# A change to a kernel

A Trainium2 kernel in Tile for eight cores. Each change is traced through the code before it is run; then its result is given, and at the end why.

## The inputs

From the reference program:

~~~python
D_MODEL = 1024
BATCH = 1
SEQ = 256
DEPTH = 2
ATT_HEADS = 8
ATT_HEAD_DIM = 64
ATT_WIDTH = ATT_HEADS * ATT_HEAD_DIM
Q_BLOCK = 128
SSM_GROUP = 16
SSM_WIDTH = D_MODEL // 2
SSM_GROUPS = SSM_WIDTH // SSM_GROUP
SSM_STATE = 64
DT_MIN = 1e-3
DT_MAX = 1e-1
D_FF = 256 * ((8 * D_MODEL // 3 + 255) // 256)
N_EXPERTS = 8
TOP_K = 2
N_DENSE = (DEPTH + 1) // 2
N_MOE = DEPTH // 2
N_IN = 3 * ATT_WIDTH + ATT_HEADS + SSM_WIDTH + 2 * D_MODEL
EPS = 1e-6
kernel_name = 'fox_s5_gated_hybrid_moe_block'
~~~

## The kernel

This version passes the check below. Parts that the changes do not touch are left out, as marked.

~~~python
from concourse import mybir
import concourse.bass as bass
AX = ("core_a", "core_b", "hbm")
BF = mybir.dt.bfloat16
F32 = mybir.dt.float32
HF = mybir.dt.float16
ACT = mybir.ActivationFunctionType
OP = mybir.AluOpType
AXL = mybir.AxisListType
G8 = [list(range(8))]
PI = 3.141592653589793
MAGIC = 12582912.0
# ... lines 13 to 23 left out
class K:
    pass
def kernel(tc, ins, outs):
    nc = tc.nc
    pid = nc.partition_id()
# ... lines 29 to 31 left out
def body(tc, nc, ins, outs, pid, cst, wk, wt, pp):
    V, S, P, T, D = nc.vector, nc.scalar, nc.gpsimd, nc.tensor, nc.sync
# ... lines 34 to 36 left out
    def t(pool, shape, dt, name, tag=None, bufs=None):
        uid[0] += 1
        kw = {}
        if bufs is not None:
            kw["bufs"] = bufs
        return pool.tile(shape, dt, name=f"{name}_{uid[0]}", tag=tag or name, **kw)
    def ps_small(shape, dt=F32):
        return t(pp, shape, dt, "pss", "pss", 2)
    def ps_big(shape, dt=F32):
        cyc[0] += 1
        if moe[0] or cyc[0] % 6 >= 4:
            return t(pp, shape, dt, "psb", "psb", 2)
        return t(pp, shape, dt, "psa", "psa", 4)
    def bcast(out, inp, **kw):
        sizes = kw.pop("sizes", None)
        with tc.collective(replica_groups=G8, shared_outs=[out], sems=1) as cc:
            (recv,) = cc.sems
# ... lines 54 to 63 stand in the diff
                a = a[:, 0]
            P.tensor_copy(a[:, 0:1], gate[0])
            gate[0] = None
        return tile
    def load_ada(l, a):
        w = W([128, 8, 256], "wa")
        D.dma_start(out=w[:], in_=ins["w_ada"][l, :, bass.ds(pid * 256 + a * 2048, 256)].rearrange("(p k) f -> p k f", k=8))
        return w
# ... lines 72 to 85 stand in the diff
        D.dma_start(out=m.glu[:], in_=ins["w_glu"][l].rearrange("(p g) n -> p g n", g=4))
        m.prj = W([128, 16, 128], "wprj")
        D.dma_start(out=m.prj[:, 0:4], in_=ins["w_proj_att"][l].rearrange("(p g) n -> p g n", g=4))
        D.dma_start(out=m.prj[:, 4:8], in_=ins["w_proj_ssm"][l].rearrange("(p g) n -> p g n", g=4))
# ... lines 90 to 96 stand in the diff
    S.dma_start(out=lamr[0:4, :], in_=ins["lam_re"][:, :, :].rearrange("l (c g) p -> (l c) (g p)", c=2))
# ... lines 98 to 107 stand in the diff
    NM = 69
# ... lines 109 to 114 stand in the diff
    P.dma_start(out=craw[:, :, 1], in_=ins["c_im"].rearrange("l g h p -> (g h) l p"))
    P.dma_start(out=bst[:, 0], in_=ins["b_re"].rearrange("l (c g) p h -> (g p) (l c) h", c=2))
    P.dma_start(out=bst[:, 1], in_=ins["b_im"].rearrange("l (c g) p h -> (g p) (l c) h", c=2))
    onesn = t(cst, [128, 128], BF, "onesn")
# ... lines 119 to 124 stand in the diff
    x_own = t(cst, [128, 2, 128], BF, "x_own")
    P.dma_start(out=x_own[:], in_=ins["x"][0, :, bass.ds(pid * 128, 128)].rearrange("(i p) d -> p i d", p=128))
    tri = t(cst, [128, 384], BF, "tri")
    P.memset(tri[:], 1.0)
    P.affine_select(out=tri[:], in_=tri[:], pattern=[[1, 384]], compare_op=OP.is_ge, fill=0.0, base=-128, channel_multiplier=-1)
# ... lines 130 to 146 stand in the diff
        P.dma_start(out=gv[:, 4], in_=ins["g_final"].rearrange("(p k) -> p k", k=8))
        P.dma_start(out=brow[:, 1], in_=ins["b_ada"][1].rearrange("(a r f) -> r a f", a=3, r=8)[bass.ds(pid, 1)])
# ... lines 149 to 181 stand in the diff
        V.tensor_copy(o[:], pt[:, part, :])
        return o
    def scale(pt, part, g, name):
# ... lines 185 to 205 stand in the diff
            sl = slice(2 * j, 2 * j + 2)
            V.tensor_tensor(sq[:, sl], xT[:, sl], xT[:, sl], op=OP.mult)
        S.activation(sq[:, 6:8], xT[:, 6:8], ACT.Square)
        r = K()
        if not cols_only:
            pm = ps_small([128, 256])
# ... lines 212 to 230 stand in the diff
    def s5_setup():
        pl = ps_small([128, 12], BF)
        T.transpose(pl[:, 0:8], lamr[:], ident[:8, :8])
        ldr = t(wk, [4, 2, 64], BF, "ldr")
        V.tensor_copy(ldr[:], ldt[:].unsqueeze(2).to_broadcast([4, 2, 64]))
        T.transpose(pl[:, 8:12], ldr[:].rearrange("p a b -> p (a b)"), ident[:4, :4])
        lam = t(cst, [128, 12], F32, "lam")
        V.tensor_copy(lam[:], pl[:])
        lr, li, ld = lam[:, 0:4], lam[:, 4:8], lam[:, 8:12]
        m = K()
        def s(name, shape=(128, 4)):
            return t(wk, list(shape), F32, "s5_" + name)[:]
        dt, ang, lrd = s("dt"), s("ang"), s("lrd")
# ... lines 244 to 250 stand in the diff
        def reduce_angle(out, a, n):
            V.tensor_scalar(n, a, 1.0 / (2 * PI), MAGIC, op0=OP.mult, op1=OP.add)
# ... lines 253 to 259 stand in the diff
        sh3 = (128, 4, NM)
# ... lines 261 to 273 stand in the diff
        m.r4 = t(cst, [128, 4, 2, 64], F32, "r4")
        P.tensor_copy(m.r4[:], mg[:, :, 4:5].unsqueeze(2).to_broadcast([128, 4, 2, 64]))
        P.memset(m.r4[:, :, :, 0:1], 0.0)
        n1, den, d2, kre, kim, t1, t2 = s("n1"), s("den"), s("d2"), s("kre"), s("kim"), s("t1"), s("t2")
        a1, b1 = are[:, :, 1], aim[:, :, 1]
        V.tensor_tensor(den, lr, lr, op=OP.mult)
        V.tensor_tensor(d2, li, li, op=OP.mult)
        V.tensor_tensor(den, den, d2, op=OP.add)
        V.reciprocal(den, den)
        V.tensor_scalar(n1, a1, 1.0, None, op0=OP.subtract)
        V.tensor_tensor(kre, n1, lr, op=OP.mult)
        V.tensor_tensor(t1, b1, li, op=OP.mult)
        V.tensor_tensor(kim, b1, lr, op=OP.mult)
        V.tensor_tensor(t2, n1, li, op=OP.mult)
        V.tensor_tensor(kre, kre, t1, op=OP.add)
        V.tensor_tensor(kim, kim, t2, op=OP.subtract)
        V.tensor_tensor(kre, kre, den, op=OP.mult)
        V.tensor_tensor(kim, kim, den, op=OP.mult)
# ... lines 292 to 294 left out
        def bc(v):
            return v.unsqueeze(2).to_broadcast(list(sb))
        V.tensor_tensor(bbr, br, bc(kre), op=OP.mult)
        P.tensor_tensor(bt1, bi, bc(kim), op=OP.mult)
        V.tensor_tensor(bbi, bi, bc(kre), op=OP.mult)
        P.tensor_tensor(bt2, br, bc(kim), op=OP.mult)
        V.tensor_tensor(bbr, bbr, bt1, op=OP.subtract)
        V.tensor_tensor(bbi, bbi, bt2, op=OP.add)
        m.bb = (bbr, bbi)
        dup = t(wk, [64, 4, 2, 64], BF, "dup")
        V.tensor_copy(dup[:], craw[:].rearrange("p l i s -> p (l i) s").unsqueeze(2).to_broadcast([64, 4, 2, 64]))
        pc = ps_small([128, 2, 2, 2, 2, 16], BF)
        for n in range(4):
            T.transpose(pc[:, n // 2, n % 2].rearrange("p a b c -> p (a b c)"), dup[:, n].rearrange("p a b -> p (a b)"), ident[:64, :64])
        m.ct = t(cst, [128, 2, 2, 2, 16], F32, "ct")
        for g in range(2):
# ... lines 311 to 317 stand in the diff
        are, aim = (v[:, cs_] for v in m0.a)
        bbr, bbi = (v[:, cs_] for v in m0.bb)
# ... lines 320 to 335 stand in the diff
            for c in range(2):
                for g in range(2):
                    rw = slice(g * 64, g * 64 + 64)
                    o = (2 * c + g) * 16
                    (V if g else P).tensor_tensor(dst[rw, c, 0, :, o:o + 16], q[0][rw, c], q[1][rw, c], op=OP.subtract)
                    if flip:
                        V.scalar_tensor_tensor(dst[rw, c, 1, :, o:o + 16], q[2][rw, c], -1.0, q[3][rw, c], op0=OP.mult, op1=OP.subtract)
                    else:
                        V.tensor_tensor(dst[rw, c, 1, :, o:o + 16], q[2][rw, c], q[3][rw, c], op=OP.add)
        cmul(bbr, bbi, 4, bw, False)
        cmul(ct[:, l, 0], ct[:, l, 1], 5, m.cA, True)
        m.bT = t(cst, [64, 2, 2, 4, 128], BF, f"bT{l}")
        for c in range(2):
# ... lines 349 to 355 stand in the diff
            n = 0
            for c in range(2):
                for i in range(2):
                    mm(pk[:, j, :], bw[:, c, i, j, :], m.cA[:, c, i, 0, :], n == 0, n == 3)
                    n += 1
        m.kT = t(cst, [64, 4, 64], BF, f"kT{l}")
        V.tensor_copy(m.kT[:], pk[:])
        m.dg = t(cst, [64, 64], BF, f"dg{l}")
        dk = t(wk, [64, 1], F32, "dk")
        V.tensor_copy(dk[:], dsk[:, l:l + 1])
        V.tensor_scalar(m.dg[:], ident[:64, :64], dk[:], None, op0=OP.mult)
        m.hb = t(cst, [128, 4], F32, f"hb{l}")
        V.tensor_scalar(m.hb[:], bgl[:, l], 0.5, None, op0=OP.mult)
# ... lines 369 to 376 stand in the diff
        mm(pu[:], zr[:, 0:128], r.std[:], False, True)
        uq = t(wk, [128, 256], HF, "uq")
        V.tensor_tensor(uq[:], pu[:], r.b[:], op=OP.mult)
        u, qs = uq[0:64], uq[64:128]
        pv = ps_big([128, 2, 65])
# ... lines 382 to 399 stand in the diff
        V.tensor_tensor(nl[:], nl[:], ab[:], op=OP.add)
        lb = t(wk, [128, 2, 2, 128], HF, "lb", "lb", 1)
        hi = t(wk, [128, 2], HF, "nlhi")
        V.tensor_copy(hi[:], nl[:])
        V.tensor_copy(lb[:, 0], hi[:].unsqueeze(2).to_broadcast([128, 2, 128]))
        V.tensor_tensor(lb[:, 1], nl[:].unsqueeze(2).to_broadcast([128, 2, 128]), lb[:, 0], op=OP.subtract)
        v = t(wk, [128, 2, 64], HF, "v")
        for i in range(2):
            S.activation(v[:, i], pv[:, i, 0:64], ACT.Copy, scale=r.c[:, i:i + 1])
        pk = ps_big([128, 256])
        hq = slice(64, 128)
        for k in range(8):
            mm(pk[hq], wA[:, k, 128:192], X[:, k, :], k == 0, False)
        mm(pk[hq], zr[:, 128:192], r.std[:], False, True)
        ks = t(wk, [128, 256], HF, "ks")
        V.scalar_tensor_tensor(ks[hq], pk[hq], 0.125, r.b[hq], op0=OP.mult, op1=OP.mult)
        ks = ks[hq]
        pV = ps_big([128, 2, 2, 64])
# ... lines 418 to 421 left out
        cosb = s5.cos[:, :, 5:NM].unsqueeze(2).to_broadcast([128, 2, 2, 64])
        sinb = s5.sin[:, :, 5:NM].unsqueeze(2).to_broadcast([128, 2, 2, 64])
        m1 = t(wk, [128, 2, 2, 64], F32, "sm1")
        m2 = t(wk, [128, 2, 2, 64], F32, "sm2")
        V.tensor_tensor(m1[:], pV[:], cosb, op=OP.mult)
        V.tensor_tensor(m2[:], pV[:], sinb, op=OP.mult)
        bt = t(wk, [128, 2, 2, 64], F32, "sbt")
        V.tensor_tensor(bt[:, :, 0], m1[:, :, 0], m2[:, :, 1], op=OP.add)
        V.tensor_tensor(bt[:, :, 1], m1[:, :, 1], m2[:, :, 0], op=OP.subtract)
        w = t(wk, [128, 2, 2, 64], F32, "sw")
        fl = "p c i s -> p (c i s)"
        V.tensor_tensor_scan(w[:].rearrange(fl), s5.r4[:].rearrange(fl), bt[:].rearrange(fl), 0.0, OP.mult, OP.add)
        V.tensor_tensor(m1[:], w[:], cosb, op=OP.mult)
        V.tensor_tensor(m2[:], w[:], sinb, op=OP.mult)
        V.tensor_tensor(Sx[:, :, 0, 1:64], m1[:, :, 0, 0:63], m2[:, :, 1, 0:63], op=OP.subtract)
        V.tensor_tensor(Sx[:, :, 1, 1:64], m1[:, :, 1, 0:63], m2[:, :, 0, 0:63], op=OP.add)
        py = ps_big([64, 256])
        for j in range(4):
            o = py[:, j::4]
            mm(o, s5.dg[:], u[:, j::4], True, False)
            for jj in range(j + 1):
# ... lines 443 to 449 stand in the diff
        for i in range(2):
            nk = 128 * (i + 1)
            pS = ps_big([128, 256])
            n = 0
            for s_ in range(2):
                for j in range(i + 1):
                    mm(pS[:, 0:nk], lb[:, s_, j, :], tri[:, 128 - 128 * j:128 - 128 * j + nk], n == 0, False)
                    n += 1
            mm(pS[:, 0:nk], ident[:], negm[:, 0:256] if i else negm[:, 128:256], False, False)
            mm(pS[:, 0:nk], qs[:, i * 128:(i + 1) * 128], ks[:, 0:nk], False, True)
            mx = t(wk, [128, 1], F32, "mx", "mx", 2)
            V.tensor_reduce(mx[:], pS[:, 0:nk], axis=AXL.X, op=OP.max, negate=True)
            pr = t(wk, [128, 256], HF, "pr", "pr", 2)
            rs = t(wk, [128, 1], F32, "rs", "rs", 2)
            S.activation(pr[:, 0:nk], pS[:, 0:nk], ACT.Exp, bias=mx[:], accum_out=rs[:])
            V.reciprocal(rs[:], rs[:])
            dr = t(wk, [128, 128], HF, "dr", "dr", 2)
            V.tensor_scalar(dr[:], ident[:], rs[:], None, op0=OP.mult)
            pms.append((pr, dr))
        for j in range(2):
            ptr = ps_big([128, 256])
            for i in range(j, 2):
                mm(ptr[:, i * 128:(i + 1) * 128], pms[i][0][:, j * 128:(j + 1) * 128], pms[i][1][:], True, True)
            (V.tensor_copy if j else S.copy)(pT[:, j, j * 128:256], ptr[:, j * 128:256])
        po = ps_big([64, 256])
        mm(po[:], v[:, 0, :], pT[:, 0, :], True, False)
        mm(po[:, 128:256], v[:, 1, :], pT[:, 1, 128:256], False, True)
        S.copy(ot[:], po[:])
        att = t(wk, [128, 4, 256], HF, "att", "att", 1)
# ... lines 479 to 501 stand in the diff
            mm(pa[:], wm.prj[:, g, :], att[:, g, :], g == 0, g == 3)
        m1 = t(wk, [128, 256], F32, "mx1", "sm1")
        V.scalar_tensor_tensor(m1[:], gt[0][:], 1.0, pa[:], op0=OP.add, op1=OP.mult)
        y4 = t(wk, [128, 4, 256], HF, "y4", "y4", 1)
        for m in range(4):
            pz = ps_big([128, 256])
# ... lines 508 to 522 stand in the diff
    AG8 = dict(repeat="R (q g) f -> S (R q) g f", sizes=dict(g=8, q=16))
    x_r = t(cst, [128, 256], F32, "x_r")
# ... lines 525 to 564 stand in the diff
    z0 = mix_zrows(0, wm0, sh1)
    px = ps_big([128, 256], BF)
# ... lines 567 to 579 stand in the diff
        a, b = W([128, 5, 352], "wda"), W([128, 3, 352], "wdb")
        D.dma_start(out=a[:], in_=src[:, 0:5])
        D.dma_start(out=b[:], in_=src[:, 5:8])
        wd13.append([a[:, k] for k in range(5)] + [b[:, k] for k in range(3)])
# ... lines 584 to 606 stand in the diff
        pab = ps_big([128, 2, 256])
        for i in range(2):
            for k in range(8):
                mm(pab[:nf, i, :], wd13[i][k][:, j * 128:j * 128 + nf], xT[:, k, :], k == 0, False)
            mm(pab[:nf, i, :], zd[:, i, j * 128:j * 128 + nf], r.std[:], False, True)
# ... lines 612 to 635 stand in the diff
        for nm, ws in (("w1_moe", w1s), ("w3_moe", w3s)):
            w = W([128, 8, 256], nm)
            D.dma_start(out=w[:], in_=ins[nm][0, 0, :, b * 256:(b + 1) * 256].rearrange("(p k) f -> p k f", k=8))
            ws.append(w)
        w = W([128, 2, 1024], "w2_moe")
        D.dma_start(out=w[:], in_=ins["w2_moe"][0, 0, b * 256:(b + 1) * 256].rearrange("(k p) f -> p k f", p=128))
        w2s.append(w)
    gate[0] = xT[0:1, 0, 0:1]
    for b in range(2):
# ... lines 645 to 669 stand in the diff
    am = {}
    def moe_up(j):
        if j % 2 == 0 and j // 2 + 3 < NB:
            load_moe(j // 2 + 3)
        pab = ps_big([128, 2, 256])
        for i, ws in enumerate((w1s, w3s)):
# ... lines 676 to 682 stand in the diff
    def moe_down(j):
        for d in range(8):
            mm(acc[d // 2][:, d % 2, :], w2s[j // 2][:, j % 2, d * 128:(d + 1) * 128], am[j][:], j == 0 and d % 2 == 0, j == 21 and d % 2 == 1)
    moe_up(0)
    moe_up(1)
    pl = ps_small([128, 2, 8])
    for i in range(2):
        mm(pl[:, i, :], ones[0:1, :], brr[:], True, False)
# ... lines 691 to 694 left out
    gb = t(wk, [128, 2, 128], HF, "gb")
    pgb = ps_small([128, 256])
    for i in range(2):
        m8 = t(wk, [128, 8], F32, "m8")
        V.max(out=m8[:], in_=lg[:, i, :])
# ... lines 700 to 702 left out
        S.activation(ex[:], lg[:, i, :], ACT.Exp, bias=nm[:])
        gm = t(wk, [128, 8], F32, "gm")
        V.scalar_tensor_tensor(gm[:], lg[:, i, :], m8[:, 1:2], ex[:], op0=OP.is_ge, op1=OP.mult)
        sm = t(wk, [128, 1], F32, "smm")
        V.tensor_reduce(sm[:], gm[:], axis=AXL.X, op=OP.add)
        V.reciprocal(sm[:], sm[:])
        V.tensor_scalar(gm[:], gm[:], sm[:], None, op0=OP.mult)
# ... lines 710 to 726 stand in the diff
        obv = ob[:].rearrange("p (q k) -> p k q", k=8)
        for hh in range(2):
            po = ps_big([128, 4, 128])
            for k in range(4):
                kk = 4 * hh + k
                mm(po[:, k, :], xT[:, kk, i * 128:(i + 1) * 128], gdg[:, kk, :], True, True)
            if hh:
                V.tensor_scalar(obv[:, 4:8], po[:], r.c[:, i:i + 1], None, op0=OP.mult)
            else:
                S.activation(obv[:, 0:4], po[:], ACT.Copy, scale=r.c[:, i:i + 1])
        D.dma_start(out=outs[0][0, i * 128:(i + 1) * 128, :], in_=ob[:])
~~~

## The check

Each version is built for the chip and then run in the instruction-level simulator with its race detector on. The run must end, and the outputs must be finite and agree with the reference within bounds. A version can fail by a data race, a semaphore race, a deadlock, NaN or inf, wrong values, a read of memory that it has not written, or a refusal by the build. The simulator fills memory that was never written with NaN and refuses most reads of bytes that still belong to an earlier tile. Tile gives a tile its slot at its first write; tiles of one tag take their slots in the order in which the code first writes them, while other ready work may be reordered; a deadlock over slots is found when the kernel is built.

## Change 1, to the kernel above

~~~diff
--- before.py
+++ after.py
@@ -54,10 +54,30 @@
             n = cc.remote_dma_broadcast_einops(out, inp, remote_sem=recv, sizes=sizes, **kw)
             cc.wait_inc(recv, n, acquire=[out])
     def mm(out, lhsT, rhs, start, stop):
-        T.matmul(out, lhsT=lhsT, rhs=rhs, start=start, stop=stop)
+        return T.matmul(out, lhsT=lhsT, rhs=rhs, start=start, stop=stop)
+    def dep(later, earlier):
+        tc.add_manual_dep(later.ins, earlier.ins.name,
+                          mybir.DependencyInfo(mybir.DependencyClass.NoSync, mybir.DependencyReason.SCHED_ONLY),
+                          reason="keep this engine's order")
+    last_tanh = [None]
+    lnexp = [None]
+    def tanh(out, in_, **kw):
+        i = S.activation(out, in_, ACT.Tanh, **kw)
+        last_tanh[0] = i
+        return i
+    def load_lnexp(after):
+        p = S.preload_act_table_set("natural_log_exp_and_others")
+        dep(p, after)
+        lnexp[0] = p
+    def warm(after, n=8):
+        pd = ps_big([128, 512])
+        for j in range(n):
+            i = mm(pd[:, 0:384], ident[:], tri[:], True, True)
+            if j == 0:
+                dep(i, after)
     gate = [None]
     def W(shape, name):
-        tile = t(wt, shape, BF, name, "W4", 23)
+        tile = t(wt, shape, BF, name, "W4", 20)
         if gate[0] is not None:
             a = tile[0:1, 0]
             while len(a.shape) > 2:
@@ -72,14 +92,13 @@
     def load_mix(l):
         m = K()
         src = ins["w_in"][l].rearrange("(p k) f -> p k f", k=8)
-        m.A = W([128, 8, 256], "wA")
+        m.A = W([128, 8, 257], "wA")
         for i, base in enumerate((1544, 0, 512, 1024)):
             D.dma_start(out=m.A[:, :, i * 64:(i + 1) * 64], in_=src[:, :, bass.ds(pid * 64 + base, 64)])
+        D.dma_start(out=m.A[:, :, 256:257], in_=src[:, :, bass.ds(pid + 1536, 1)])
         m.G = W([128, 8, 256], "wG")
         for i, base in enumerate((2056, 3080)):
             D.dma_start(out=m.G[:, :, i * 128:(i + 1) * 128], in_=src[:, :, bass.ds(pid * 128 + base, 128)])
-        m.F = t(cst, [128, 8, 1], BF, f"wF{l}")
-        D.dma_start(out=m.F[:], in_=src[:, :, bass.ds(pid + 1536, 1)])
         return m
     def load_mix2(l, m):
         m.glu = W([128, 4, 512], "wglu")
@@ -90,7 +109,10 @@
         D.dma_start(out=m.prj[:, 8:16], in_=ins["w_out"][l].rearrange("(p g) n -> p g n", g=8))
     c_pk = t(cst, [128, 8], BF, "c_pk")
     S.dma_start(out=c_pk[:], in_=ins["c"][0, :].rearrange("(p k) -> p k", k=8))
+    brow = t(cst, [1, 2, 3, 256], BF, "brow")
+    S.dma_start(out=brow[:, 0], in_=ins["b_ada"][0].rearrange("(a r f) -> r a f", a=3, r=8)[bass.ds(pid, 1)])
     wa00 = load_ada(0, 0)
+    gv = t(cst, [128, 5, 8], BF, "gv")
     x_tok = W([128, 2, 1024], "x_tok")
     D.dma_start(out=x_tok[:], in_=ins["x"][0, :, :].rearrange("(i p) d -> p i d", p=128))
     lamr = t(cst, [8, 128], BF, "lamr")
@@ -98,10 +120,13 @@
     S.dma_start(out=lamr[4:8, :], in_=ins["lam_im"][:, :, :].rearrange("l (c g) p -> (l c) (g p)", c=2))
     ldt = t(cst, [4, 2], BF, "ldt")
     S.dma_start(out=ldt[:], in_=ins["log_dt"][:, :].rearrange("l (c g) -> (l c) g", c=2))
-    brow = t(cst, [1, 2, 3, 256], BF, "brow")
-    S.dma_start(out=brow[:, 0], in_=ins["b_ada"][0].rearrange("(a r f) -> r a f", a=3, r=8)[bass.ds(pid, 1)])
-    gv = t(cst, [128, 5, 8], BF, "gv")
     S.dma_start(out=gv[:, 0:2], in_=ins["g_mix"].rearrange("l (p k) -> p l k", k=8))
+    bfx = t(cst, [1, 2, 257], BF, "bfx")
+    V.memset(bfx[:], 0.0)
+    bgr = t(cst, [1, 2, 256], BF, "bgr")
+    S.dma_start(out=bfx[:, :, 256:257], in_=ins["b_forget"].rearrange("l o -> o l").unsqueeze(2))
+    S.dma_start(out=bgr[:].rearrange("o l (a p) -> o l a p", a=2),
+                in_=ins["b_gate"].rearrange("l (a r p) -> r l a p", a=2, r=8)[bass.ds(pid, 1)])
     ident = t(cst, [128, 128], BF, "ident")
     P.memset(ident[:], 1.0)
     P.affine_select(out=ident[:], in_=ident[:], pattern=[[-1, 128]], compare_op=OP.is_equal, fill=0.0, base=0, channel_multiplier=1)
@@ -109,6 +134,12 @@
     mult = t(cst, [128, NM], F32, "mult")
     P.iota(mult[:, 0:5], pattern=[[1, 5]], base=0, channel_multiplier=0, allow_small_or_imprecise_dtypes=True)
     P.iota(mult[:, 5:NM], pattern=[[4, 64]], base=0, channel_multiplier=0, allow_small_or_imprecise_dtypes=True)
+    bws, cAs = [], []
+    for l in range(2):
+        bws.append(t(cst, [128, 2, 2, 4, 64], BF, f"bw{l}"))
+        cAs.append(t(cst, [128, 2, 2, 5, 64], BF, f"cA{l}"))
+        V.memset(bws[l][:], 0.0)
+        V.memset(cAs[l][:], 0.0)
     bst = t(cst, [128, 2, 4, 16], BF, "bst")
     craw = t(cst, [64, 2, 2, 64], BF, "craw")
     P.dma_start(out=craw[:, :, 0], in_=ins["c_re"].rearrange("l g h p -> (g h) l p"))
@@ -119,6 +150,8 @@
     V.memset(onesn[:], 1.0 / 1024.0)
     ones = t(cst, [128, 128], BF, "ones")
     V.memset(ones[:], 1.0)
+    onef = t(cst, [1, 1], F32, "onef")
+    V.memset(onef[:], 1.0)
     eps = t(cst, [128, 1], F32, "eps")
     V.memset(eps[:], 1e-6)
     wm0 = load_mix(0)
@@ -130,17 +163,11 @@
     negm = t(cst, [128, 256], BF, "negm")
     P.memset(negm[:], 0.0)
     P.affine_select(out=negm[:], in_=negm[:], pattern=[[-1, 256]], compare_op=OP.is_ge, fill=-1e30, base=128, channel_multiplier=1)
-    bfr = t(cst, [1, 2], BF, "bfr")
-    bgr = t(cst, [1, 2, 256], BF, "bgr")
     dsk = t(cst, [64, 2], BF, "dsk")
     bgl = t(cst, [128, 2, 4], BF, "bgl")
     wrr = t(cst, [128, 8, 8], BF, "wrr")
     brr = t(cst, [1, 8], BF, "brr")
     def late_params():
-        P.dma_start(out=bfr[:], in_=ins["b_forget"].rearrange("l o -> o l"))
-        for l in range(2):
-            P.dma_start(out=bgr[:, l].rearrange("o (a p) -> o a p", a=2),
-                        in_=ins["b_gate"][l].rearrange("(a r p) -> r a p", a=2, r=8)[bass.ds(pid, 1)])
         P.dma_start(out=dsk[:], in_=ins["d_skip"].rearrange("l g h -> (g h) l"))
         P.dma_start(out=bgl[:], in_=ins["b_glu"].rearrange("l (p m) -> p l m", m=4))
         P.dma_start(out=gv[:, 2:4], in_=ins["g_ffn"].rearrange("l (p k) -> p l k", k=8))
@@ -149,33 +176,42 @@
         P.dma_start(out=wrr[:], in_=ins["w_router"][0].rearrange("(p k) e -> p k e", k=8))
         P.dma_start(out=brr[:], in_=ins["b_router"][0:1, :])
     th = t(wk, [128, 8], F32, "c_th")
-    S.activation(th[:], c_pk[:], ACT.Tanh, scale=0.5)
+    tanh(th[:], c_pk[:], scale=0.5)
     cs = t(wk, [128, 8], F32, "c_s")
     V.scalar_tensor_tensor(cs[:], th[:], 1.0, c_pk[:], op0=OP.add, op1=OP.mult)
     condT = t(cst, [128, 8], HF, "condT")
     V.tensor_scalar(condT[:], cs[:], 0.5, None, op0=OP.mult)
-    def ada(l, a, wa):
-        pa = ps_small([1, 256])
-        for k in range(8):
-            mm(pa[:], condT[:, k:k + 1], wa[:, k, :], k == 0, False)
-        mm(pa[:], ones[0:1, 0:1], brow[:, l, a, :], False, True)
-        mine = t(wk, [1, 256], HF, "ada_m")
-        V.tensor_copy(mine[:], pa[:])
-        row = t(wk, [1, 8, 256], HF, "ada_r", "ada_r", 2)
-        bcast(row[:], mine[:], repeat="R p f -> S p R f")
-        fl = row[:].rearrange("o r f -> o (r f)")
-        pt = ps_small([128, 2, 8])
-        for part in range(2):
+    def ada(l, was, a0, after=None):
+        n = len(was)
+        mine = t(wk, [1, n, 256], HF, "ada_m", "ada_m", 1)
+        for i, wa in enumerate(was):
+            pa = ps_small([1, 256])
             for k in range(8):
-                mm(pt[:, part, k:k + 1], fl[:, part * 1024 + k:(part + 1) * 1024:8], ones[0:1, 0:1], True, True)
-        return pt, fl
-    def own_gate(fl, part, l):
-        g = t(wk, [1, 128], HF, "ogr", "ogr", 1)
-        V.tensor_copy(g[:], fl[:, bass.ds(pid * 128 + part * 1024, 128)])
-        pg = ps_small([128, 1])
-        mm(pg[:], g[:], ones[0:1, 0:1], True, True)
+                m = mm(pa[:], condT[:, k:k + 1], wa[:, k, :], k == 0, False)
+                if after is not None:
+                    dep(m, after)
+                    after = None
+            mm(pa[:], ones[0:1, 0:1], brow[:, l, a0 + i, :], False, True)
+            (V.tensor_copy if i % 2 == 0 else S.copy)(mine[:, i], pa[:])
+        row = t(wk, [1, n, 8, 256], HF, "ada_r", "ada_r", 1)
+        bcast(row[:], mine[:], repeat="R p a f -> S p a R f")
+        fl = row[:].rearrange("o a r f -> o (a r f)")
+        if n == 1:
+            pt = ps_small([128, 2, 8])
+            for part in range(2):
+                for k in range(8):
+                    mm(pt[:, part, k:k + 1], fl[:, part * 1024 + k:(part + 1) * 1024:8], ones[0:1, 0:1], True, True)
+            return pt, fl
+        bounce = tc.dram_tile([n * 2048], HF, name=f"ada_d{l}")
+        P.dma_start(out=bounce[:].unsqueeze(0), in_=fl)
+        pt = t(cst, [128, 2 * n, 8], HF, f"ada_t{l}")
+        P.dma_start(out=pt[:], in_=bounce[:].rearrange("(a p k) -> p a k", p=128, k=8))
+        return pt, bounce
+    def own_gate(row, part, l):
+        g = t(cst, [128, 1], HF, f"ogr{l}_{part}")
+        P.dma_start(out=g[:], in_=row[bass.ds(pid * 128 + part * 1024, 128)].unsqueeze(1))
         o = t(cst, [128, 1], F32, f"og{l}_{part}")
-        V.tensor_scalar(o[:], pg[:], 0.5, None, op0=OP.mult)
+        V.tensor_scalar(o[:], g[:], 0.5, None, op0=OP.mult)
         return o
     def shift(pt, part, name):
         o = t(cst, [128, 8], HF, name)
@@ -185,21 +221,25 @@
         o = t(cst, [128, 8], F32, name)
         V.scalar_tensor_tensor(o[:], pt[:, part, :], 1.0, g, op0=OP.add, op1=OP.mult)
         return o
-    def zrow(out, sh, views, extra):
+    def zrow(out, sh, views, extra, after=None):
         n = views[0].shape[-1]
         pz = ps_small([1, n])
         for k in range(8):
-            mm(pz[:], sh[:, k:k + 1], views[k], k == 0, k == 7 and extra is None)
+            i = mm(pz[:], sh[:, k:k + 1], views[k], k == 0, k == 7 and extra is None)
+            if after is not None and k == 0:
+                dep(i, after)
         if extra is not None:
             mm(pz[:], ones[0:1, 0:1], extra, False, True)
         S.copy(out, pz[:])
-    def fold(tiles, A):
+    def fold(tiles, A, after=None):
         n = 0
         for views in tiles:
             for k in range(8):
-                e = (V, P)[n % 2]
+                e = P if n % 4 == 3 and after is None else V
                 n += 1
-                e.tensor_scalar(views[k].bitcast(HF), views[k], A[:, k:k + 1], None, op0=OP.mult)
+                i = e.tensor_scalar(views[k].bitcast(HF), views[k], A[:, k:k + 1], None, op0=OP.mult)
+                if after is not None:
+                    dep(i, after)
     def rms(xT, cols_only=False, rows_only=False):
         sq = t(wk, [128, 8, 256], BF, "sq", "sq", 1)
         for j in range(3):
@@ -212,19 +252,28 @@
             for k in range(8):
                 mm(pm[:], onesn[:], sq[:, k, :], k == 0, k == 7)
             ln = t(wk, [128, 256], F32, "rln", "y2")
-            S.activation(ln[:], pm[:], ACT.Ln, bias=eps[:])
+            i = S.activation(ln[:], pm[:], ACT.Ln, bias=eps[:])
+            if lnexp[0] is not None:
+                dep(i, lnexp[0])
             r.b = t(wk, [128, 256], F32, "rb", "rb", 2)
             S.activation(r.b[:], ln[:], ACT.Exp, scale=-0.5)
             r.std = t(wk, [1, 256], HF, "rstd", "rstd", 2)
             S.activation(r.std[:], ln[0:1], ACT.Exp, scale=0.5)
-        if rows_only:
+            if not rows_only:
+                pc = ps_small([128, 2])
+                for i in range(2):
+                    mm(pc[:, i:i + 1], r.b[0:1, i * 128:(i + 1) * 128], onef[:], True, True)
+                r.c = t(wk, [128, 2], F32, "rc", "rc", 2)
+                V.tensor_copy(r.c[:], pc[:])
             return r
         pc = ps_small([128, 2])
         for i in range(2):
             for k in range(8):
                 mm(pc[:, i:i + 1], sq[:, k, i * 128:(i + 1) * 128], onesn[:, 0:1], k == 0, k == 7)
         lc = t(wk, [128, 2], F32, "rlc")
-        S.activation(lc[:], pc[:], ACT.Ln, bias=eps[:])
+        i = S.activation(lc[:], pc[:], ACT.Ln, bias=eps[:])
+        if lnexp[0] is not None:
+            dep(i, lnexp[0])
         r.c = t(wk, [128, 2], F32, "rc", "rc", 2)
         S.activation(r.c[:], lc[:], ACT.Exp, scale=-0.5)
         return r
@@ -244,7 +293,7 @@
         S.activation(dt, ld, ACT.Exp)
         V.tensor_tensor(ang, li, dt, op=OP.mult)
         V.tensor_tensor(lrd, lr, dt, op=OP.mult)
-        C1, C2, C3 = 6.28125, 0.0019350051879882812, 3.019916050561733e-07
+        C1, C2 = 6.28125, 0.0019353071795862
         mg = s("mg", (128, 4, 5))
         for c in range(4):
             S.activation(mg[:, c], mult[:, 0:5], ACT.Exp, scale=lrd[:, c:c + 1])
@@ -253,7 +302,6 @@
             V.tensor_scalar(n, n, MAGIC, None, op0=OP.subtract)
             V.scalar_tensor_tensor(out, n, -C1, a, op0=OP.mult, op1=OP.add)
             V.scalar_tensor_tensor(out, n, -C2, out, op0=OP.mult, op1=OP.add)
-            V.scalar_tensor_tensor(out, n, -C3, out, op0=OP.mult, op1=OP.add)
             V.tensor_scalar(out, out, PI, -PI, op0=OP.min, op1=OP.max)
         tn, th = s("tn"), s("th")
         reduce_angle(th, ang, tn)
@@ -261,13 +309,12 @@
         ph, fr, wr = s("ph", sh3), s("fr", sh3), s("wr", sh3)
         V.tensor_tensor(ph, mult[:].unsqueeze(1).to_broadcast(list(sh3)), th.unsqueeze(2).to_broadcast(list(sh3)), op=OP.mult)
         reduce_angle(fr, ph, wr)
-        V.tensor_scalar(wr, fr, PI / 2, None, op0=OP.is_gt)
-        V.scalar_tensor_tensor(ph, wr, -2 * PI, fr, op0=OP.mult, op1=OP.add)
-        V.tensor_scalar(ph, ph, PI / 2, PI, op0=OP.add, op1=OP.min)
         m.sin = t(cst, [128, 4, NM], F32, "sin")
         m.cos = t(cst, [128, 4, NM], F32, "cos")
         S.activation(m.sin[:], fr, ACT.Sin)
-        S.activation(m.cos[:], ph, ACT.Sin)
+        S.activation(ph, fr, ACT.Sin, scale=0.5)
+        load_lnexp(S.activation(ph, ph, ACT.Square))
+        V.tensor_scalar(m.cos[:], ph, -2.0, 1.0, op0=OP.mult, op1=OP.add)
         are, aim = s("are", (128, 4, 5)), s("aim", (128, 4, 5))
         V.tensor_tensor(are, mg, m.cos[:, :, 0:5], op=OP.mult)
         V.tensor_tensor(aim, mg, m.sin[:, :, 0:5], op=OP.mult)
@@ -311,7 +358,7 @@
             V.tensor_copy(m.ct[g * 64:(g + 1) * 64], pc[g * 64:(g + 1) * 64, :, :, :, g, :])
         m.a = (are, aim)
         return m
-    def s5_layer(l, m0):
+    def s5_layer(l, m0, after=None, after_pe=None):
         m = K()
         cs_ = slice(2 * l, 2 * l + 2)
         m.sin, m.cos, m.r4 = m0.sin[:, cs_], m0.cos[:, cs_], m0.r4[:, cs_]
@@ -320,16 +367,15 @@
         ct = m0.ct
         def s(name, shape):
             return t(wk, list(shape), F32, "s5_" + name)[:]
-        bw = t(wk, [128, 2, 2, 4, 64], BF, "bw", "bw", 1)
-        P.memset(bw[:], 0.0)
-        m.cA = t(cst, [128, 2, 2, 5, 64], BF, f"cA{l}")
-        P.memset(m.cA[:], 0.0)
+        bw, m.cA = bws[l], cAs[l]
         def cmul(xr, xi, n, dst, flip):
             sn = (128, 2, n, 16)
             q = [s(f"q{i}", (128, 2, 5, 16))[:, :, 0:n] for i in range(4)]
             xb = [v.unsqueeze(2).to_broadcast(list(sn)) for v in (xr, xi)]
             ab = [v[:, :, 0:n].unsqueeze(3).to_broadcast(list(sn)) for v in (are, aim)]
-            V.tensor_tensor(q[0], xb[0], ab[0], op=OP.mult)
+            i0 = V.tensor_tensor(q[0], xb[0], ab[0], op=OP.mult)
+            if after is not None:
+                dep(i0, after)
             P.tensor_tensor(q[1], xb[1], ab[1], op=OP.mult)
             V.tensor_tensor(q[2], xb[0], ab[1], op=OP.mult)
             V.tensor_tensor(q[3], xb[1], ab[0], op=OP.mult)
@@ -349,7 +395,10 @@
             pb = ps_small([64, 2, 4, 128], BF)
             for i in range(2):
                 for j in range(4):
-                    T.transpose(pb[:, i, j, :], bw[:, c, i, j, :], ident[:])
+                    x = T.transpose(pb[:, i, j, :], bw[:, c, i, j, :], ident[:])
+                    if after_pe is not None:
+                        dep(x, after_pe)
+                        after_pe = None
             (V.tensor_copy if c else S.copy)(m.bT[:, c], pb[:])
         pk = ps_small([64, 4, 64])
         for j in range(4):
@@ -369,8 +418,8 @@
         return m
     Sx = t(cst, [128, 2, 2, 64], BF, "Sx")
     V.memset(Sx[:], 0.0)
-    def mixer(l, X, r, wm, s5, zr):
-        wA, wG, wF = wm.vA, wm.vG, wm.vF
+    def mixer(l, X, r, wm, s5, zr, hook_yg=None):
+        wA, wG = wm.vA, wm.vG
         pu = ps_big([128, 256])
         for k in range(8):
             mm(pu[:], wA[:, k, 0:128], X[:, k, :], k == 0, False)
@@ -382,18 +431,15 @@
         for i in range(2):
             tk = slice(i * 128, (i + 1) * 128)
             for k in range(8):
-                mm(pv[:, i, 64:65], X[:, k, tk], wF[:, k, :], k == 0, False)
-            mm(pv[:, i, 64:65], r.std[:, tk], zr[:, 256:257], False, True)
-        for i in range(2):
-            tk = slice(i * 128, (i + 1) * 128)
-            for k in range(8):
-                mm(pv[:, i, 0:64], X[:, k, tk], wA[:, k, 192:256], k == 0, False)
-            mm(pv[:, i, 0:64], r.std[:, tk], zr[:, 192:256], False, True)
+                mm(pv[:, i, :], X[:, k, tk], wA[:, k, 192:257], k == 0, False)
+            mm(pv[:, i, :], r.std[:, tk], zr[:, 192:257], False, True)
         xf = t(wk, [128, 2], F32, "xf")
         V.tensor_tensor(xf[:].unsqueeze(2), pv[:, :, 64:65], r.c[:].unsqueeze(2), op=OP.mult)
         ab = t(wk, [128, 2], F32, "ab")
         V.scalar_tensor_tensor(ab[:], xf[:], -1.0, xf[:], op0=OP.mult, op1=OP.max)
-        S.activation(ab[:], ab[:], ACT.Exp, scale=-1.0)
+        i = S.activation(ab[:], ab[:], ACT.Exp, scale=-1.0)
+        if lnexp[0] is not None:
+            dep(i, lnexp[0])
         S.activation(ab[:], ab[:], ACT.Ln, bias=1.0)
         nl = t(wk, [128, 2], F32, "nl")
         V.tensor_scalar(nl[:], xf[:], -1.0, 0.0, op0=OP.mult, op1=OP.max)
@@ -443,7 +489,7 @@
                 mm(o, s5.kT[:, j - jj, :], u[:, jj::4], False, False)
             for c in range(2):
                 for i in range(2):
-                    mm(o, s5.cA[:, c, i, j + 1, :], Sx[:, c, i, :], False, c == 1 and i == 1)
+                    lasty = mm(o, s5.cA[:, c, i, j + 1, :], Sx[:, c, i, :], False, c == 1 and i == 1)
         ot = t(wk, [64, 256], HF, "ot")
         pT = t(wk, [128, 2, 256], HF, "pT")
         pms = []
@@ -479,23 +525,26 @@
         ag4 = dict(repeat="R (q g) f -> S (R q) g f", sizes=dict(g=4, q=16))
         bcast(att[:], ot[:], **ag4)
         y2 = t(wk, [64, 256], F32, "y2")
-        S.activation(y2[:], py[:], ACT.Square)
-        V.tensor_scalar(y2[:], y2[:], 0.044715, 1.0, op0=OP.mult, op1=OP.add)
-        V.tensor_tensor(y2[:], y2[:], py[:], op=OP.mult)
-        S.activation(y2[:], y2[:], ACT.Tanh, scale=0.7978845608028654)
+        S.activation(y2[:], py[:], ACT.Square, scale=0.044715 ** 0.5)
+        V.scalar_tensor_tensor(y2[:], y2[:], 1.0, py[:], op0=OP.add, op1=OP.mult)
+        tanh(y2[:], y2[:], scale=0.7978845608028654)
         yo = t(wk, [64, 256], HF, "yo")
         V.scalar_tensor_tensor(yo[:], y2[:], 1.0, py[:], op0=OP.add, op1=OP.mult)
         yg = t(wk, [128, 4, 256], HF, "yg", "yg", 1)
         bcast(yg[:], yo[:], **ag4)
+        if hook_yg is not None:
+            hook_yg()
         gt = []
         for j in range(2):
             pg = ps_big([128, 256])
             for k in range(8):
-                mm(pg[:], wG[:, k, 128 * j:128 * j + 128], X[:, k, :], k == 0, False)
+                x = mm(pg[:], wG[:, k, 128 * j:128 * j + 128], X[:, k, :], k == 0, False)
+                if k == 0:
+                    dep(x, lasty)
             mm(pg[:], zr[:, 257 + 128 * j:385 + 128 * j], r.std[:], False, True)
             g_ = t(wk, [128, 256], F32, f"gate{j}")
             V.tensor_tensor(g_[:], pg[:], r.b[:], op=OP.mult)
-            S.activation(g_[:], g_[:], ACT.Tanh, scale=0.5)
+            tanh(g_[:], g_[:], scale=0.5)
             gt.append(g_)
         pa = ps_big([128, 256])
         for g in range(4):
@@ -508,15 +557,17 @@
             for g in range(4):
                 mm(pz[:], wm.glu[:, g, m::4], yg[:, g, :], g == 0, g == 3)
             z = t(wk, [128, 256], F32, "z", "z", 2)
-            S.activation(z[:], pz[:], ACT.Tanh, scale=0.25, bias=s5.hb[:, m:m + 1])
+            tanh(z[:], pz[:], scale=0.25, bias=s5.hb[:, m:m + 1])
             V.scalar_tensor_tensor(y4[:, m, :], z[:], 1.0, yg[:, m, :], op0=OP.add, op1=OP.mult)
         pz = ps_big([128, 256])
         for g in range(4):
-            mm(pz[:], wm.prj[:, 4 + g, :], y4[:, g, :], g == 0, g == 3)
+            lastm = mm(pz[:], wm.prj[:, 4 + g, :], y4[:, g, :], g == 0, g == 3)
         m2 = t(wk, [128, 256], F32, "mx2", "sm2")
         V.scalar_tensor_tensor(m2[:], gt[1][:], 1.0, pz[:], op0=OP.add, op1=OP.mult)
         mixed = t(wk, [128, 256], HF, "mixed")
-        V.scalar_tensor_tensor(mixed[:], m2[:], 0.25, m1[:], op0=OP.mult, op1=OP.add)
+        load_lnexp(last_tanh[0])
+        mixer.last = V.scalar_tensor_tensor(mixed[:], m2[:], 0.25, m1[:], op0=OP.mult, op1=OP.add)
+        warm(lastm, 20)
         mxa = t(wk, [128, 8, 256], HF, "xch", "xch", 1)
         bcast(mxa[:], mixed[:], **AG8)
         return mxa
@@ -525,40 +576,51 @@
     def add_residual(src, g):
         xb = t(wk, [128, 256], HF, "xb")
         V.scalar_tensor_tensor(xb[:], src, g[:], x_r[:], op0=OP.mult, op1=OP.add)
-        V.scalar_tensor_tensor(x_r[:], src, g[:], x_r[:], op0=OP.mult, op1=OP.add)
+        add_residual.lastv = V.scalar_tensor_tensor(x_r[:], src, g[:], x_r[:], op0=OP.mult, op1=OP.add)
         xn = t(wk, [128, 8, 256], HF, "xT", "xT", 2)
         bcast(xn[:], xb[:], **AG8)
         return xn
-    def mix_out(wm, mxa, g):
+    def mix_out(wm, mxa, g, fill):
         pw = ps_big([128, 256])
         for k in range(8):
-            mm(pw[:], wm.prj[:, 8 + k, :], mxa[:, k, :], k == 0, k == 7)
-        return add_residual(pw[:], g)
-    def exchange_parts(part, g):
+            lastm = mm(pw[:], wm.prj[:, 8 + k, :], mxa[:, k, :], k == 0, k == 7)
+        mix_out.last = lastm
+        if fill:
+            warm(lastm, fill)
+        xn = add_residual(pw[:], g)
+        mix_out.lastv = add_residual.lastv
+        return xn
+    def exchange_parts(part, g, fill):
         rx = t(wk, [128, 8, 256], HF, "xch", "xch", 1)
         bcast(rx[:], part[:], rearrange="R p S f -> S p R f")
         pr = ps_big([128, 256])
         for r in range(8):
-            mm(pr[:], ident[:], rx[:, r, :], r == 0, r == 7)
-        return add_residual(pr[:], g)
-    def mix_zrows(l, wm, sh):
+            lastm = mm(pr[:], ident[:], rx[:, r, :], r == 0, r == 7)
+        exchange_parts.last = lastm
+        if fill:
+            warm(lastm, fill)
+        xn = add_residual(pr[:], g)
+        exchange_parts.lastv = add_residual.lastv
+        return xn
+    def mix_zrows(l, wm, sh, after=None):
         z = t(cst, [1, 513], HF, f"zr{l}")
-        zrow(z[:, 0:256], sh, [wm.A[:, k, :] for k in range(8)], None)
-        zrow(z[:, 256:257], sh, [wm.F[:, k, :] for k in range(8)], bfr[:, l:l + 1])
-        zrow(z[:, 257:513], sh, [wm.G[:, k, :] for k in range(8)], bgr[:, l])
+        zrow(z[:, 0:257], sh, [wm.A[:, k, :] for k in range(8)], bfx[:, l], after)
+        zrow(z[:, 257:513], sh, [wm.G[:, k, :] for k in range(8)], bgr[:, l], after)
         return z
     s5c = s5_setup()
-    late_params()
+    p00, f00 = ada(0, [wa00], 0)
+    A1 = scale(p00, 1, gv[:, 0], "A10")
+    sh1 = shift(p00, 0, "sh10")
+    late_ln = lnexp[0]
+    load_lnexp(last_tanh[0])
     x0 = t(wk, [128, 8, 256], HF, "xT", "xT", 2)
     for k in range(8):
         px = ps_big([128, 256], BF)
         for i in range(2):
             T.transpose(px[:, i * 128:(i + 1) * 128], x_tok[:, i, k::8], ident[:])
         (V.tensor_copy if k % 2 else S.copy)(x0[:, k, :], px[:])
-    p00, f00 = ada(0, 0, wa00)
-    A1 = scale(p00, 1, gv[:, 0], "A10")
-    sh1 = shift(p00, 0, "sh10")
     r0 = rms(x0)
+    lnexp[0] = late_ln
     X = t(wk, [128, 8, 256], HF, "xT", "xT", 2)
     for k in range(8):
         (P if k % 4 == 3 else V).tensor_scalar(X[:, k, :], x0[:, k, :], A1[:, k:k + 1], None, op0=OP.mult)
@@ -567,13 +629,22 @@
     for i in range(2):
         T.transpose(px[:, i * 128:(i + 1) * 128], x_own[:, i, :], ident[:])
     V.tensor_copy(x_r[:], px[:])
+    late_params()
     s50 = s5_layer(0, s5c)
-    wm0.vA, wm0.vG, wm0.vF = wm0.A, wm0.G, wm0.F
+    wm0.vA, wm0.vG = wm0.A, wm0.G
     gate[0] = f00[:, 0:1]
     load_mix2(0, wm0)
     wa01 = load_ada(0, 1)
     wa02 = load_ada(0, 2)
-    mxa = mixer(0, X, r0, wm0, s50, z0)
+    q = K()
+    def during_mixer0():
+        p0, f0 = ada(0, [wa01, wa02], 1)
+        q.sh2 = shift(p0, 1, "sh20")
+        q.g10 = own_gate(f0, 0, 0)
+        q.A2 = scale(p0, 2, gv[:, 2], "A20")
+        q.g20 = own_gate(f0, 3, 0)
+    mxa = mixer(0, X, r0, wm0, s50, z0, during_mixer0)
+    wa1 = [load_ada(1, a) for a in range(3)]
     wd13 = []
     for nm in ("w1_dense", "w3_dense"):
         src = ins[nm][0].rearrange("(p k) f -> p k f", k=8)
@@ -584,23 +655,23 @@
     wd2a, wd2b = W([128, 2, 1024], "wd2a"), W([128, 1024], "wd2b")
     D.dma_start(out=wd2a[:], in_=ins["w2_dense"][0, 0:256].rearrange("(k p) f -> p k f", p=128))
     D.dma_start(out=wd2b[0:96], in_=ins["w2_dense"][0, 256:352])
-    p01, f01 = ada(0, 1, wa01)
-    sh2 = shift(p01, 1, "sh20")
-    g10 = own_gate(f01, 0, 0)
-    p02, f02 = ada(0, 2, wa02)
-    A2 = scale(p02, 0, gv[:, 2], "A20")
-    g20 = own_gate(f02, 1, 0)
+    xT = mix_out(wm0, mxa, q.g10, 0)
     zd = t(cst, [1, 2, 352], HF, "zd")
     for i in range(2):
-        zrow(zd[:, i], sh2, wd13[i], None)
-    fold(wd13, A2)
+        zrow(zd[:, i], q.sh2, wd13[i], None)
+    fold(wd13, q.A2)
     wd13 = [[w.bitcast(HF) for w in ws] for ws in wd13]
-    xT = mix_out(wm0, mxa, g10)
     gate[0] = xT[0:1, 0, 0:1]
-    wa1 = [load_ada(1, 0)]
     wm1 = load_mix(1)
     load_mix2(1, wm1)
-    wa1 += [load_ada(1, a) for a in (1, 2)]
+    p1, f1 = ada(1, wa1, 0, mix_out.last)
+    A11 = scale(p1, 1, gv[:, 1], "A11")
+    sh11 = shift(p1, 0, "sh11")
+    sh2f = t(cst, [128, 8], F32, "sh2f")
+    V.tensor_copy(sh2f[:], p1[:, 3, :])
+    q.g11 = own_gate(f1, 2, 1)
+    A21 = scale(p1, 4, gv[:, 3], "A21")
+    q.g21 = own_gate(f1, 5, 1)
     r = rms(xT)
     acts = t(wk, [128, 3, 256], HF, "acts", "y4", 1)
     for j, nf in enumerate(NF):
@@ -612,24 +683,22 @@
         f13 = t(wk, [128, 2, 256], F32, "f13", "f13", 2)
         V.tensor_tensor(f13[:nf], pab[:nf], r.b[:nf].unsqueeze(1).to_broadcast([nf, 2, 256]), op=OP.mult)
         tt = t(wk, [128, 256], F32, "ftt", "ftt", 2)
-        S.activation(tt[:nf], f13[:nf, 0], ACT.Tanh, scale=0.5)
+        tanh(tt[:nf], f13[:nf, 0], scale=0.5)
         V.scalar_tensor_tensor(tt[:nf], tt[:nf], 1.0, f13[:nf, 0], op0=OP.add, op1=OP.mult)
         V.tensor_tensor(acts[:nf, j, :], tt[:nf], f13[:nf, 1], op=OP.mult)
+    load_lnexp(last_tanh[0])
     part = t(wk, [128, 8, 256], HF, "part", "part", 1)
     for d in range(8):
         pd = ps_big([128, 256])
         for j, nf in enumerate(NF):
             w2 = wd2b[:96] if j == 2 else wd2a[:, j]
-            mm(pd[:], w2[:, d * 128:(d + 1) * 128], acts[:nf, j, :], j == 0, j == 2)
-        (V.tensor_copy if d % 2 else S.copy)(part[:, d, :], pd[:])
-    p10, _ = ada(1, 0, wa1[0])
-    A1 = scale(p10, 1, gv[:, 1], "A11")
-    sh1 = shift(p10, 0, "sh11")
-    z1 = mix_zrows(1, wm1, sh1)
-    fold([[wm1.A[:, k, :] for k in range(8)], [wm1.G[:, k, :] for k in range(8)], [wm1.F[:, k, :] for k in range(8)]], A1)
-    wm1.vA, wm1.vG, wm1.vF = (w[:].bitcast(HF) for w in (wm1.A, wm1.G, wm1.F))
-    s51 = s5_layer(1, s5c)
-    xT = exchange_parts(part, g20)
+            lastm = mm(pd[:], w2[:, d * 128:(d + 1) * 128], acts[:nf, j, :], j == 0, j == 2)
+        lastv = (V.tensor_copy if d % 2 else S.copy)(part[:, d, :], pd[:])
+    z1 = mix_zrows(1, wm1, sh11, lastm)
+    xT = exchange_parts(part, q.g20, 0)
+    s51 = s5_layer(1, s5c, exchange_parts.lastv, exchange_parts.last)
+    fold([[wm1.A[:, k, :] for k in range(8)], [wm1.G[:, k, :] for k in range(8)]], A11, lastv)
+    wm1.vA, wm1.vG = (w[:].bitcast(HF) for w in (wm1.A, wm1.G))
     NB = 11
     w1s, w3s, w2s = [], [], []
     def load_moe(b):
@@ -645,25 +714,13 @@
         load_moe(b)
     r = rms(xT)
     mxa = mixer(1, xT, r, wm1, s51, z1)
-    p11, f11 = ada(1, 1, wa1[1])
-    sh2f = t(cst, [128, 8], F32, "sh2f")
-    V.tensor_copy(sh2f[:], p11[:, 1, :])
-    g11 = own_gate(f11, 0, 1)
-    p12, f12 = ada(1, 2, wa1[2])
-    A2 = scale(p12, 0, gv[:, 3], "A21")
-    g21 = own_gate(f12, 1, 1)
-    gf = t(cst, [128, 8], F32, "gfin")
-    V.tensor_copy(gf[:], gv[:, 4])
-    gdg = t(cst, [128, 8, 128], BF, "gdg")
-    for k in range(8):
-        V.tensor_scalar(gdg[:, k, :], ident[:], gf[:, k:k + 1], None, op0=OP.mult)
-    xT = mix_out(wm1, mxa, g11)
+    xT = mix_out(wm1, mxa, q.g11, 22)
     gate[0] = xT[0:1, 0, 0:1]
     load_moe(2)
     r = rms(xT, rows_only=True)
     h = t(wk, [128, 8, 256], HF, "h", "h", 1)
     for k in range(8):
-        V.scalar_tensor_tensor(h[:, k, :], xT[:, k, :], A2[:, k:k + 1], r.b[:], op0=OP.mult, op1=OP.mult)
+        V.scalar_tensor_tensor(h[:, k, :], xT[:, k, :], A21[:, k:k + 1], r.b[:], op0=OP.mult, op1=OP.mult)
         S.activation(h[:, k, :], h[:, k, :], ACT.Identity, bias=sh2f[:, k:k + 1])
     acc = [t(pp, [128, 2, 256], F32, "acc", "psa", 4) for _ in range(4)]
     moe[0] = True
@@ -676,7 +733,7 @@
             for k in range(8):
                 mm(pab[:, i, :], ws[j // 2][:, k, (j % 2) * 128:(j % 2 + 1) * 128], h[:, k, :], k == 0, k == 7)
         tt = t(wk, [128, 256], F32, "ftt", "ftt", 2)
-        S.activation(tt[:], pab[:, 0], ACT.Tanh, scale=0.5)
+        tanh(tt[:], pab[:, 0], scale=0.5)
         V.scalar_tensor_tensor(tt[:], tt[:], 1.0, pab[:, 0], op0=OP.add, op1=OP.mult)
         am[j] = t(wk, [128, 256], HF, "am", "am", 3)
         V.tensor_tensor(am[j][:], tt[:], pab[:, 1], op=OP.mult)
@@ -710,17 +767,23 @@
         V.tensor_copy(gb[:, i, :], gm[:, bass.ds(pid, 1)].to_broadcast([128, 128]))
         mm(pgb[:, i * 128:(i + 1) * 128], gb[:, i, :], ident[:], True, True)
     gcol = t(wk, [128, 256], F32, "gcol", "y2")
-    V.tensor_copy(gcol[:], pgb[:])
+    glast = V.tensor_copy(gcol[:], pgb[:])
+    gf = t(cst, [128, 8], F32, "gfin")
+    dep(V.tensor_copy(gf[:], gv[:, 4]), glast)
+    gdg = t(cst, [128, 8, 128], BF, "gdg")
+    for k in range(8):
+        V.tensor_scalar(gdg[:, k, :], ident[:], gf[:, k:k + 1], None, op0=OP.mult)
     for j in range(2, 22):
         moe_up(j)
         moe_down(j - 2)
     moe_down(20)
     moe_down(21)
+    load_lnexp(last_tanh[0])
     part = t(wk, [128, 8, 256], HF, "part", "part", 1)
     for n in range(4):
         moe[0] = False
         V.tensor_tensor(part[:, 2 * n:2 * n + 2], acc[n][:], gcol[:].unsqueeze(1).to_broadcast([128, 2, 256]), op=OP.mult)
-    xT = exchange_parts(part, g21)
+    xT = exchange_parts(part, q.g21, 8)
     r = rms(xT, cols_only=True)
     for i in range(2):
         ob = t(wk, [128, 1024], BF, "ob", "f13", 2)
~~~

### Trace

1. Hunks in order.
 - Helpers: `mm` returns its instruction; new `dep`, `tanh`, `load_lnexp` and `warm` (one PSUM tile from `ps_big`); tag `W4` goes from 23 to 20 slots.
 - `load_mix`: `m.A` is 257 wide with the forget column at 256; `m.F` is gone.
 - `brow`, `gv`, `bfx`, `bgr` move to ACT-queue loads. `bws` and `cAs` become constants zeroed by `V`. `onef` is new. `late_params` shrinks.
 - `ada`: takes several weights, with `ada_m` and `ada_r` at one slot and a DRAM bounce for n > 1. `own_gate` reads that bounce.
 - `zrow`, `fold`, `rms`: order edges; `r.c` is made by an fp32 matmul.
 - `s5_setup`: two-term angle reduction, cosine from a half-angle sine.
 - `mixer`: 65-wide `pv`, hook, gelu rewrite, warm-up.
 - Main flow: reordered; ada work of both layers merged; `gdg` moved.

2. `W4` slots. Does 20 close a cycle? Tiles in write order: 1 `wa00`, 2 `x_tok`, 3-4 `wm0.A/G`, 5-6 `glu/prj`, 7-8 `wa01/wa02`, 9-11 `wa1`, 12-15 the four dense tiles, 16-17 `wd2a/b`, 18-21 layer 1, then three per MoE block from 22. Tile 21 needs tile 1, last read in the first `ada`. Blocks 0 and 1 (22-27) need 2-7: the last readers are the x transposes, mixer 0, `mix_out` 0 and the hook's `ada`, all earlier in code. Block 2 (28-30) needs `wa02` and two of `wa1`, read before. Block 3 at `moe_up(0)` needs 11-13, read by dense. Block 6 at j=6 (40-42) needs 20, 21 and 22; 22 is `w1s[0]`, last read in `moe_up(1)`. Block 7 at j=8 needs 23-25; 24 is `w2s[0]`, last read in `moe_down(1)` at j=3. Block 10 at j=14 needs 32-34; 33 is `w2s[3]`, last read in `moe_down(7)` at j=9. Every reuse follows its readers in code order, so program order is a valid schedule.

3. Space. `[128, 8, 257]` in bf16 is 4112 bytes, 4128 if rounded to 32. 20 × 4128 = 82,560 against 23 × 4096 = 94,208, so 11,648 bytes are freed. Growth: `ada_r` 12,288 against 8,192, one more `bw` of 2,048, `bfx` 1,028, `ada_m` 1,536, and small columns. The sum of growth stays below what was freed.

4. Does `add_manual_dep(later.ins, earlier.ins.name, ...)` point the right way, and can it drop a real wait? The form is from-instruction, then the name of the one it follows; `later` is always traced after `earlier`. Pairs checked: preload after tanh or Square (ACT); Ln/Exp after preload (ACT); warm, gate, zrow, ada and transpose matmuls after matmuls (PE); `i0`, `fold` and the `gf` copy after vector ops. `lastv` at d=7 is `V.tensor_copy`, and `fold` with `after` picks only `V`. So each pair stays on one engine, and neither member reads the other's output, so no data edge is replaced.

5. PSUM in `warm`. `pd` is [128, 512] fp32 = 2048 bytes, one bank; 384 columns are written and nothing reads them. Could it meet `acc`? `acc` needs four `psa` slots at `moe_down(0)`; every earlier `ps_big` tile has its last reader before that. In the mixer, `py` is live across `pS` ×2, `ptr` ×2 and `po`; the sixth next tile is `pg`, and `yo`, the last reader of `py`, precedes it. No four-way hold arises.

6. `pv`. The old column-64 group is merged: `wA[:, k, 192:257]` with `zr[:, 192:257]`. In `zr`, 0:257 now comes from `m.A`, whose column 256 is `pid + 1536`, with bias `bfx[:, l]`, zero but for 256. The two i groups share a bank; the second start clears bits only after the first group has finished. The PSUM page of the Trainium skill says a start clears bits, not data, so group 0 survives.

7. `bfx` and `bgr` sources. `b_forget` as "l o -> o l" was [1, 2]; unsqueezed it is [1, 2, 1], matching `bfx[:, :, 256:257]`. `b_gate` gives [1, 2, 2, 128], matching the view of `bgr`. Both now go by the ACT queue, where a cast is not allowed according to the Trainium skill's DMA page. Other inputs already load into BF by that queue; these two inputs' dtype is not printed, and no line shows it to differ. `V.memset(bfx[:], 0.0)` precedes the partial DMA, and Tile orders the two.

8. `ada` layout. The row is (a, R, f), so chunk a of 2048 holds two parts of 1024; part index = 2·i + part. Layer 0 with a0=1: `sh2` part 1, `g10` 0, `A2` 2, `g20` 3, equal to old p01[1], f01[0], p02[0], f02[1]. Layer 1: `A11` 1, `sh11` 0, `sh2f` 3, `g11` 2, `A21` 4, `g21` 5, equal to the old ones. "(a p k) -> p a k" places element 8p+k of a part at [p, a, k], as the strided matmuls did. `own_gate` takes 128 elements from `pid*128 + part*1024`, one per partition.

9. Bounce ordering. Two DMAs on one queue, the second reading what the first writes, are not ordered by the queue; the Trainium skill asks for a wait on the first one's completion. The bounce comes from `tc.dram_tile`, a Tile object whose write `P.dma_start(out=bounce[:].unsqueeze(0), in_=fl)` and later reads carry tracked dependencies, so that wait is generated. The single slot of `ada_r` is next written by peers through `shared_outs=[out]`; its old readers (the gate copy of `f00`, then the layer 0 bounce write) come earlier in code.

10. Does gating block the Pool queue? The copy into `wm1.A` waits for `xT` of `mix_out`, which needs `q.g10`, loaded by a Pool DMA inside the hook, traced earlier. No reverse need exists.

11. `rms`. `r.b[0:1, i*128:...]` as fp32 lhsT [1, 128] with `onef` fp32 [1, 1] gives [128, 1]; all partitions of `r.b` hold the same row, so `r.c` is right. Rows-only returns without `r.c`, and that caller uses `r.b` only.

12. Arithmetic. 6.28125 + 0.0019353071795862 is 2π; the dropped third term was folded into C2. cos = 1 − 2 sin²(fr/2), with fr/2 within ±π/2. gelu: Square with scale √0.044715, then (+1)·py, equals the old polynomial. Tables: a missing function would give garbage, but a load is normally placed before each activation that needs one.

13. Reads before writes. `gv[:, 2]`, `bgl` and `dsk` come from `late_params`, traced before `s5_layer` and the hook. `brow[:, 1]` is used only in layer 1. `bws` and `cAs` are zeroed up front. `z1` reads raw `wm1` before `fold` overwrites in place, and Tile keeps that write-after-read.

14. Weighing. No step reached a fault. The riskiest new access is the read of the DRAM bounce after its write; it rests on `bounce = tc.dram_tile(...)` being tracked. Next come the unprinted dtypes of step 7. The forecast is that the version passes.

Verdict before the run: it passes the check (chance of passing: 77 in 100).

### Result

The version passed the check.

## Why change 1 passed

A near version read memory that it had not written, or went out of bounds:

~~~text
concourse.bass_interp.WorkerFailure: Worker process crashed during simulation: 1 (exit code 1), 2 (exit code 1), 3 (exit code 1), 4 (exit code 1), 5 (exit code 1), 6 (exit code 1), 7 (exit code 1), 8 (exit code 1)
Worker 1 raised RuntimeError: Attempt to read data for sbuf tensor dsk_27_178 (id: 32) accessed memory that's uninitialized
(The other workers' errors are in this exception's `raised`, and on stderr.)
~~~

From that version to this one (the hunks that bear on the fault; 14 others are left out):

~~~diff
--- before.py
+++ after.py
@@ -622,7 +630,7 @@
         T.transpose(px[:, i * 128:(i + 1) * 128], x_own[:, i, :], ident[:])
     V.tensor_copy(x_r[:], px[:])
+    late_params()
     s50 = s5_layer(0, s5c)
-    late_params()
-    wm0.vA, wm0.vG, wm0.vF = wm0.A, wm0.G, wm0.F
+    wm0.vA, wm0.vG = wm0.A, wm0.G
     gate[0] = f00[:, 0:1]
     load_mix2(0, wm0)
~~~

The easiest break was the moved `late_params()`. It holds the only printed loads of `dsk`, `bgl` and `gv[:, 2:4]`. `s5_layer` reads two of them: `V.tensor_copy(dk[:], dsk[:, l:l + 1])` and `V.tensor_scalar(m.hb[:], bgl[:, l], 0.5, None, op0=OP.mult)`.

The first kernel called `late_params()` straight after `s5_setup()`. Change 1 removes it there and puts it back after `V.tensor_copy(x_r[:], px[:])`, just ahead of `s50 = s5_layer(0, s5c)`. That order gives the read of `dsk` an earlier write to wait for.

The near version has the same two calls swapped: `s50 = s5_layer(0, s5c)`, then `late_params()`. There the `dk` copy is traced with no write of `dsk` before it, and Tile's tracking takes dependencies in traced order, so the later DMA can only be held behind the read. The message names exactly this tensor: `dsk_27_178` "accessed memory that's uninitialized".

The rule comes from the code and the message together: a load must be traced before the first read of the part of the tile that it writes. The other differing lines that are printed do not write `dsk`.

On a chip. No chip run of this version is shown, and a pass in the simulator leaves that open.

The trace in hindsight. Step 13 decided it: "traced before `s5_layer` and the hook" is the protecting order, though step 14 ranked the DRAM bounce as riskier.

False words. Step 1, "`brow`, `gv`, `bfx`, `bgr` move to ACT-queue loads": `brow[:, 0]` and `gv[:, 0:2]` were already loaded with `S.dma_start`; only the forget and gate biases moved off Pool. Step 1 also says that `cAs` "become constants": `m.cA` was already a `cst` tile, and only its creation and zeroing moved. Step 2, "needs 11-13, read by dense": tile 11 is the third `wa1`, read by `ada(1, wa1, 0, mix_out.last)`; only 12 and 13 are dense, and the slot conclusion stands. Step 3 counts `ada_m` growth as 1,536 bytes; the old tile already held 512, so growth is at most 1,024. Step 9's list of old `ada_r` readers leaves out the `pt` matmuls of the `n == 1` branch, which also come earlier in code.

The pass settles, for build and simulator, the dtype doubt of step 7 and the tracked bounce of step 9, which rested on builder behaviour.

To carry over. When a change moves a call that loads parameters, list every tile, or part of a tile, that it writes and confirm that the call still stands before the first traced reader of each such part, including readers inside helper functions such as `s5_layer`.
